# A change to a kernel

A Trainium2 kernel in Tile for eight cores. Each change is traced through the code before it is run; then its result is given, and at the end why.

## The inputs

From the reference program:

~~~python
D_MODEL = 1024
BATCH = 1
SEQ = 512
DEPTH = 2
HEAD_DIM = 64
EPS = 1e-6
N_BRANCH = 3
CONV_WIDTH = D_MODEL
CONV_KERNEL = 31
RET_HEADS = 4
RET_QK_DIM = D_MODEL // RET_HEADS
RET_V_DIM = 2 * RET_QK_DIM
RET_CHUNK = 128
RET_THETA = 10000.0
ATTN_HEADS = D_MODEL // HEAD_DIM
ATTN_KV_HEADS = 4
ATTN_WINDOW = 128
ATTN_BLOCK = 128
ROPE_THETA = 500000.0
ROPE_DIM = HEAD_DIM // 4
IN_SPLITS = (
    2 * CONV_WIDTH,
    CONV_WIDTH,
    RET_HEADS * RET_QK_DIM,
    RET_HEADS * RET_QK_DIM,
    RET_HEADS * RET_V_DIM,
    RET_HEADS * RET_V_DIM,
    ATTN_HEADS * HEAD_DIM,
    ATTN_KV_HEADS * HEAD_DIM,
    ATTN_KV_HEADS * HEAD_DIM,
    ATTN_HEADS * HEAD_DIM,
    N_BRANCH * D_MODEL,
)
IN_WIDTH = sum(IN_SPLITS)
kernel_name = 'hybrid_conv_retention_swa_encoder'
_drawn_inputs = setup_float32
def setup_float32(seed: int = 0) -> dict:
    key = jax.random.key(0)
    ks = jax.random.split(key, 18)
    nrm = jax.random.normal
    f32 = jnp.float32
    ret_base = jnp.log(-jnp.log1p(-(2.0 ** (-5.0 - jnp.arange(RET_HEADS, dtype=f32)))))
    return {
        'x': nrm(ks[0], (BATCH, SEQ, D_MODEL), f32),
        'norm_g': 1.0 + 0.02 * nrm(ks[1], (DEPTH, D_MODEL), f32),
        'w_in': nrm(ks[2], (DEPTH, D_MODEL, IN_WIDTH), f32) * D_MODEL ** -0.5,
        'b_gate': 0.1 * nrm(ks[3], (DEPTH, N_BRANCH * D_MODEL), f32),
        'conv_dw': nrm(ks[4], (DEPTH, CONV_KERNEL, CONV_WIDTH), f32) * CONV_KERNEL ** -0.5,
        'conv_b': 0.02 * nrm(ks[5], (DEPTH, CONV_WIDTH), f32),
        'conv_ln_g': 1.0 + 0.02 * nrm(ks[6], (DEPTH, CONV_WIDTH), f32),
        'conv_ln_b': 0.02 * nrm(ks[7], (DEPTH, CONV_WIDTH), f32),
        'ret_decay': ret_base + 0.05 * nrm(ks[8], (DEPTH, 2, RET_HEADS), f32),
        'q_norm_g': 1.0 + 0.02 * nrm(ks[9], (DEPTH, HEAD_DIM), f32),
        'k_norm_g': 1.0 + 0.02 * nrm(ks[10], (DEPTH, HEAD_DIM), f32),
        'attn_sink': 0.5 * nrm(ks[11], (DEPTH, ATTN_HEADS), f32),
        'w_conv_out': nrm(ks[12], (DEPTH, CONV_WIDTH, D_MODEL), f32) * CONV_WIDTH ** -0.5,
        'w_ret_out': nrm(ks[13], (DEPTH, RET_HEADS * RET_V_DIM, D_MODEL), f32) * (RET_HEADS * RET_V_DIM) ** -0.5,
        'w_attn_out': nrm(ks[14], (DEPTH, ATTN_HEADS * HEAD_DIM, D_MODEL), f32) * (ATTN_HEADS * HEAD_DIM) ** -0.5,
        'w_out': nrm(ks[15], (DEPTH, D_MODEL, D_MODEL), f32) * D_MODEL ** -0.5,
    }
def setup_float32(seed=0):
    import zlib
    import numpy as np
    out = dict(_drawn_inputs(seed))
    spreads = {}
    factors = {'b_gate': 2.757,
     'conv_b': 5.323,
     'conv_ln_g': 8.0,
     'conv_ln_b': 8.0,
     'q_norm_g': 8.0,
     'k_norm_g': 8.0,
     'attn_sink': 8.0}
    for name, (base, spread) in spreads.items():
        noise = np.random.default_rng([zlib.crc32(name.encode()), seed]).standard_normal(out[name].shape)
        drawn = base * np.exp(spread * noise) if base else spread * noise
        out[name] = __import__('jax').numpy.asarray(drawn.astype(out[name].dtype))
    for name, factor in factors.items():
        out[name] = (out[name] * factor).astype(out[name].dtype)
    return out
def setup_inputs():
    return {k: jnp.asarray(v).astype(jnp.bfloat16) for k, v in setup_float32(0).items()}
~~~

## The kernel

This version passes the check below. Parts that the changes do not touch are left out, as marked.

~~~python
import math
from contextlib import nullcontext
import numpy as np
import ml_dtypes
from concourse import mybir
import concourse.bass as bass
from concourse.kernels.custom_comms.operand import DstId, remote_transfer
from concourse.kernels.custom_comms.subchip_allgather import NODE, plan
from concourse.libnrt import PhysicalAddress
A = mybir.AluOpType
AF = mybir.ActivationFunctionType
AX = mybir.AxisListType
BF = mybir.dt.bfloat16
F32 = mybir.dt.float32
EPS = 1e-6
OFF = dict(a=0, b=1024, cg=2048, rq=3072, rk=4096, rv=5120, rg=7168, aq=9216, ak=10240, av=10496, ag=10752, gl=11776)
def input_shard_spec():
    return {}
def _consts():
    bf = ml_dtypes.bfloat16
    ident = np.eye(128, dtype=np.float32)
    pos = np.arange(512, dtype=np.float32)
# ... lines 23 to 42 left out
    i32 = np.tile(np.eye(32, dtype=np.float32), (4, 1))
    return dict(taps=taps.reshape(62, 288).astype(bf), i32=i32.astype(bf), ident=ident.astype(bf), rcs=np.stack([rcos, rsin], 1).astype(bf), arope=arope.astype(np.float32),
                mask=mask.astype(bf), wsel=w.reshape(8, 32))
def kernel(tc, ins, outs):
    nc = tc.nc
    out = outs[0]
    G = [list(range(8))]
    C = {k: nc.inline_tensor(v, name="tbl_" + k) for k, v in _consts().items()}
# ... lines 51 to 57 left out
    def pair_exchange(dst, src, tag):
        with tc.collective(replica_groups=G, shared_outs=[dst], sems=1, stream=tag) as cc:
            for arm in tc.SwitchCoreId([mybir.EngineType.Pool], n=arms):
                me = plan(2, arm.node_id_4 & 1)[arm.pa.phys]
                moves = []
                for w in me.writes:
                    pa = PhysicalAddress.from_phys(w.dst)
                    moves.append(remote_transfer(dst_ids=[DstId(rid=pa.rid, pnc=pa.pnc)], dma_engine_mask=w.engines,
                                                 remote_sem=cc.sems[0].sem, src=src, dst=dst[:, me.rank]))
                cc.remote_dma_fused(moves)
            return cc.wait_inc(cc.sems[0], 16, acquire=[dst]).ins
    def exchange(dst, src, tag, **pat):
        with tc.collective(replica_groups=G, shared_outs=[dst], sems=1, stream=tag) as cc:
            (recv,) = cc.sems
            inc = cc.remote_dma_broadcast_einops(dst, src, remote_sem=recv, **pat)
            sent = nc.cur_bb.bb.instructions[-1]
            cc.wait_inc(recv, inc, acquire=[dst])
        return sent
    with tc.sbuf_pool(name="const", bufs=1) as cp, tc.sbuf_pool(name="wgt", bufs=1) as wp, \
            tc.sbuf_pool(name="act", bufs=1) as ap, tc.sbuf_pool(name="tmp", bufs=2) as tp, \
            tc.psum_pool(name="mm", bufs=6) as mm, tc.psum_pool(name="tr", bufs=2) as tr, \
            tc.manual_schedule(engines={mybir.EngineType.PE, mybir.EngineType.SP}):
        warm = cp.tile([128, 1], F32, name="warm")
        nc.vector.memset(warm[:], 0.0)
        nc.scalar.activation(out=warm[:], in_=warm[:], func=AF.Sqrt)
        rels = ap.tile([128, 2, 896], F32, name="rels", tag="rall0")
        rel, relp = rels[:, 0, :], rels[:, 1, :]
        nc.gpsimd.iota(rel, pattern=[[1, 896]], base=-384, channel_multiplier=-1, allow_small_or_imprecise_dtypes=True)
        nc.vector.tensor_scalar(out=relp, in0=rel, scalar1=0.0, scalar2=None, op0=A.max)
        split = nc.vector.tensor_scalar(out=rel, in0=rel, scalar1=0.0, scalar2=None, op0=A.min).ins
        xt = ap.tile([128, 4, 1024], BF, name="xt", tag="call")
        ident = cp.tile([128, 128], BF, name="ident")
        ng = cp.tile([16, 128], BF, name="ng")
        V = cp.tile([72, 128], BF, name="V")
        own = bass.ds(pid * 128, 128)
        nc.scalar.dma_start(out=ident[:], in_=C["ident"][:, :])
        nc.scalar.dma_start(out=ng[:], in_=ins["norm_g"][:, :].rearrange("l (k p) -> (l k) p", p=128))
        for rb in range(2):
            (nc.sync if rb % 2 == 0 else nc.scalar).dma_start(out=xt[:, rb, :], in_=ins["x"][0, rb * 128:(rb + 1) * 128, :])
        rcs = cp.tile([128, 2, 512], BF, name="rcs")
        arope = cp.tile([128, 4, 32], F32, name="arope")
        qkg = cp.tile([128, 2, 2, 64], BF, name="qkg")
        i32 = cp.tile([128, 32], BF, name="i32")
        rdec = cp.tile([128, 2, 2], BF, name="rdec")
        sinkb = cp.tile([128, 2, 2], BF, name="sinkb")
        mask = cp.tile([128, 384], BF, name="mask")
        cbrow = cp.tile([128, 2, 128], BF, name="cbrow")
        wsel = cp.tile([128, 8, 4], F32, name="wsel")
        xo = ap.tile([64, 1024], BF, name="xo", tag="xo")
        nc.gpsimd.dma_start(out=rdec[:], in_=ins["ret_decay"][:, :, bass.ds(halfg, 1)].rearrange("l t o -> (l t) o").unsqueeze(0).to_broadcast([128, 4, 1]).rearrange("p (l t) o -> p l (t o)", l=2))
        nc.gpsimd.dma_start(out=sinkb[:], in_=ins["attn_sink"][:, bass.ds(pidg * 2, 2)].unsqueeze(0).to_broadcast([128, 2, 2]))
        nc.gpsimd.dma_start(out=qkg[:, :, 0, :], in_=ins["q_norm_g"][:, :].unsqueeze(0).to_broadcast([128, 2, 64]))
        nc.gpsimd.dma_start(out=qkg[:, :, 1, :], in_=ins["k_norm_g"][:, :].unsqueeze(0).to_broadcast([128, 2, 64]))
        nc.gpsimd.dma_start(out=i32[:], in_=C["i32"][:, :])
        shift = cp.tile([62, 4, 72], BF, name="shift")
        nc.gpsimd.dma_start(out=shift[:].rearrange("p j n -> p (j n)"), in_=C["taps"][:, :])
        nc.gpsimd.dma_start(out=arope[:], in_=C["arope"][:, :, :])
        nc.gpsimd.dma_start(out=cbrow[:], in_=ins["conv_b"][:, bass.ds(pidg * 128, 128)].unsqueeze(0).to_broadcast([128, 2, 128]))
        nc.gpsimd.dma_start(out=wsel[:].rearrange("p a b -> p (a b)"), in_=C["wsel"][bass.ds(pidg, 1), :].to_broadcast([128, 32]))
        for u in range(2):
            nc.gpsimd.dma_start(out=xo[32 * u:32 * u + 32, :], in_=ins["x"][0, bass.ds(pidg * 32 + 256 * u, 32), :])
        LNG = 62
        def seg(l, dst, off, width, sel):
            nc.sync.dma_start(out=dst, in_=ins["w_in"][l][:, bass.ds(sel * width + off, width)].rearrange("(k p) c -> p k c", p=128))
        def wtile(shape, name, after=None):
            t = wp.tile(shape, BF, name=name)
            if after is not None:
                nc.vector.tensor_copy(out=t[0:1, 0, 0:1], in_=after)
            return t
        def load_v(l, W, after=None):
            W["early"] = wtile([128, 8, 1024], "w_early", after)
            W["vqkv"] = W["early"][:, :, 0:512]
            seg(l, W["vqkv"][:, :, 0:256], OFF["rv"], 256, pid)
        def load_qkv(l, W):
            seg(l, W["vqkv"][:, :, 256:384], OFF["aq"], 128, pid)
            seg(l, W["vqkv"][:, :, 384:448], OFF["ak"], 64, half)
            seg(l, W["vqkv"][:, :, 448:512], OFF["av"], 64, half)
        def load_r(l, W, after=None):
            W["r"] = W["early"][:, :, 512:768]
            if after is not None:
                nc.vector.tensor_copy(out=W["r"][0:1, 0, 0:1], in_=after)
            nc.sync.dma_start(out=W["r"], in_=ins["w_in"][l][:, bass.ds(roff + OFF["rq"], 256)].rearrange("(k p) c -> p k c", p=128))
        def load_ba(l, W):
            W["b"], W["a"] = W["early"][:, :, 768:896], W["early"][:, :, 896:1024]
            seg(l, W["b"], OFF["b"], 128, pid)
            seg(l, W["a"], OFF["a"], 128, pid)
        LATE = dict(ag=(OFF["ag"], 128), cg=(OFF["cg"], 128), rg=(OFF["rg"], 256), gl0=(OFF["gl"], 128), gl1=(OFF["gl"] + 1024, 128), gl2=(OFF["gl"] + 2048, 128))
        OUTS = dict(attn=("w_attn_out", 8), conv=("w_conv_out", 8), ret=("w_ret_out", 16))
        def load(l, W, names, after=None):
            for n in names:
                if n in LATE:
                    W[n] = wtile([128, 8, LATE[n][1]], "w_" + n, after)
                    seg(l, W[n][:], *LATE[n], pid)
                elif n in OUTS:
                    W[n] = wtile([128, OUTS[n][1], 128], "wo_" + n, after)
                    nc.sync.dma_start(out=W[n][:], in_=ins[OUTS[n][0]][l, :, bass.ds(pid * 128, 128)].rearrange("(k p) c -> p k c", p=128))
                else:
                    W[n] = wtile([128, 8, 1024], "wo_out", after)
                    nc.sync.dma_start(out=W[n][:], in_=ins["w_out"][l].rearrange("(k p) c -> p k c", p=128))
                after = None
        W = {}
        load_v(0, W)
        for rb in range(2, 4):
            nc.sync.dma_start(out=xt[:, rb, :], in_=ins["x"][0, rb * 128:(rb + 1) * 128, :])
        load_r(0, W)
        nc.sync.dma_start(out=V[0:62, :], in_=ins["conv_dw"][:, :, :].rearrange("l k c -> (l k) c")[:, own])
        nc.sync.dma_start(out=V[62:64, :], in_=ins["conv_ln_g"][:, own])
        nc.sync.dma_start(out=V[64:66, :], in_=ins["conv_ln_b"][:, own])
        nc.sync.dma_start(out=V[66:72, :], in_=ins["b_gate"][:, :].rearrange("l (b d) -> (l b) d", b=3)[:, own])
        load_qkv(0, W)
        nc.sync.dma_start(out=rcs[:], in_=C["rcs"][:, :, :])
# ... lines 169 to 171 left out
        epsb = cp.tile([128, 1], F32, name="epsb")
        nc.vector.memset(epsb[:], EPS)
        onesm = cp.tile([128, 512], BF, name="onesm")
        nc.vector.memset(onesm[:], 1.0)
        def keep_clock(n):
            ps = mm.tile([128, 512], F32, name="mmp")
            for _ in range(n):
                nc.tensor.matmul(ps[:], onesm[:, 0:128], onesm[:], start=True, stop=True)
        keep_clock(4)
        def rsqrt(y, x, n, p=128):
            i = tp.tile([128, 32], mybir.dt.int32, name="rsi")
            t = tp.tile([128, 32], F32, name="rst")
            nc.vector.tensor_scalar(out=i[0:p, 0:n], in0=x.bitcast(mybir.dt.int32), scalar1=1, scalar2=None, op0=A.logical_shift_right)
            nc.vector.tensor_scalar(out=y.bitcast(mybir.dt.int32), in0=i[0:p, 0:n], scalar1=-1.0, scalar2=float(0x5f1ffff9), op0=A.mult, op1=A.add)
            for c, d in ((0.703952253, 0.703952253 * 2.38924456), (0.5, 1.5)):
                nc.vector.scalar_tensor_tensor(out=t[0:p, 0:n], in0=y, scalar=-c, in1=y, op0=A.mult, op1=A.mult)
                nc.vector.tensor_tensor(out=t[0:p, 0:n], in0=t[0:p, 0:n], in1=x, op=A.mult)
                nc.vector.scalar_tensor_tensor(out=y, in0=t[0:p, 0:n], scalar=d, in1=y, op0=A.add, op1=A.mult)
        gps = tr.tile([128, 2, 512], BF, name="trp")
        nc.tensor.transpose(gps[:, 0, 0:16], ng[:], ident[0:16, 0:16])
        VG = cp.tile([128, 16], F32, name="VG")
        with tc.issue_after(split):
            nc.vector.tensor_copy(out=VG[:], in_=gps[:, 0, 0:16])
        hT = ap.tile([128, 8, 512], BF, name="hT", tag="hT")
        ss0 = cp.tile([128, 4], F32, name="ss0")
        rs0 = cp.tile([128, 4], F32, name="rs0")
        keep_clock(7)
        last_root = None
        def square(rb):
            r1 = slice(rb, rb + 1)
            sq = tp.tile([128, 1024], BF, name="sq", tag="sq")
            if rb % 2 == 0:
                nc.scalar.activation(out=sq[:], in_=xt[:, rb, :], func=AF.Square, accum_out=ss0[:, r1])
            else:
                nc.vector.tensor_tensor_reduce(out=sq[:], in0=xt[:, rb, :], in1=xt[:, rb, :], scale=1.0, scalar=0.0, op0=A.mult, op1=A.add,
                                               accum_out=ss0[:, r1])
        raw = ap.tile([128, 8, 512], BF, name="raw", tag="aall")
        rsb = cp.tile([128, 512], BF, name="rsb")
        rows = [None] * 4
        rv = ap.tile([128, 4, 256], BF, name="rv")
        def turn(rb):
            ps = tr.tile([128, 2, 512], BF, name="trp")
            psv = ps[:].rearrange("p a (b r) -> p (a b) r", b=4)
            for k in range(8):
                nc.tensor.transpose(psv[:, k, :], xt[:, rb, k * 128:(k + 1) * 128], ident[:])
            rs_ = slice(rb * 128, (rb + 1) * 128)
            for k in range(4):
                nc.scalar.activation(out=raw[:, k, rs_], in_=psv[:, k, :], func=AF.Copy, scale=VG[:, k:k + 1])
            nc.vector.tensor_tensor(out=raw[:, 4:8, rs_], in0=psv[:, 4:8, :], in1=VG[:, 4:8].unsqueeze(2).to_broadcast([128, 4, 128]), op=A.mult)
        def root(rb):
            r1 = slice(rb, rb + 1)
            last = nc.scalar.activation(out=ss0[:, r1], in_=ss0[:, r1], func=AF.Sqrt, scale=1.0 / 1024, bias=epsb[:]).ins
            nc.vector.reciprocal(out=rs0[:, r1], in_=ss0[:, r1])
            dg = tp.tile([128, 128], BF, name="dg")
            nc.vector.tensor_scalar(out=dg[:], in0=ident[:], scalar1=rs0[:, r1], scalar2=None, op0=A.mult)
            return dg, last
        def row_v(W, rb):
            rows[rb] = mm.tile([128, 512], F32, name="mmp")
            for k in range(8):
                nc.tensor.matmul(rows[rb][:, 0:256], raw[:, k, rb * 128:(rb + 1) * 128], W["vqkv"][:, k, 0:256], start=(k == 0), stop=(k == 7))
            nc.scalar.activation(out=rv[:, rb, :], in_=rows[rb][:, 0:256], func=AF.Copy, scale=rs0[:, rb:rb + 1])
        def norm(rb, dg):
            rs_ = slice(rb * 128, (rb + 1) * 128)
            ps = mm.tile([128, 512], F32, name="mmp")
            nc.tensor.matmul(ps[:, 0:128], onesm[:, 0:128], dg[:], start=True, stop=True)
            nc.scalar.copy(out=rsb[:, rs_], in_=ps[:, 0:128])
            return nc.vector.tensor_tensor(out=hT[:, :, rs_], in0=raw[:, :, rs_], in1=rsb[:, rs_].unsqueeze(1).to_broadcast([128, 8, 128]), op=A.mult).ins
        turn(0)
        keep_clock(2)
        square(0)
        turn(1)
        square(1)
        dg0, _ = root(0)
        row_v(W, 0)
        turn(2)
        norm(0, dg0)
        square(2)
        dg1, _ = root(1)
        row_v(W, 1)
        turn(3)
        norm(1, dg1)
        square(3)
        dg2, _ = root(2)
        row_v(W, 2)
        norm(2, dg2)
        dg3, last_root = root(3)
        row_v(W, 3)
        last_xs = norm(3, dg3)
        VH = cp.tile([128, 10], F32, name="VH")
        def channel_vectors():
            vps = tr.tile([128, 2, 512], BF, name="trp")
            nc.tensor.transpose(vps[:, 0, 0:72], V[:, :], ident[0:72, 0:72])
            nc.vector.tensor_copy(out=VH[:, 0:4], in_=vps[:, 0, LNG:LNG + 4])
            nc.vector.tensor_scalar(out=VH[:, 4:10], in0=vps[:, 0, LNG + 4:72], scalar1=0.5, scalar2=None, op0=A.mult)
        def constants():
            K = {}
            K["qkgf"] = cp.tile([128, 2, 3, 64], F32, name="qkgf")
            for h in range(2):
                nc.vector.tensor_copy(out=K["qkgf"][:, :, h, :], in_=qkg[:, :, 0, :])
            nc.vector.tensor_scalar(out=K["qkgf"][:, :, 2, :], in0=qkg[:, :, 1, :], scalar1=-0.125, scalar2=None, op0=A.mult)
            K["sinkf"] = cp.tile([128, 2, 2], F32, name="sinkf")
            nc.vector.tensor_copy(out=K["sinkf"][:], in_=sinkb[:])
            K["nsink"] = cp.tile([128, 2, 2], F32, name="nsink")
            nc.vector.tensor_scalar(out=K["nsink"][:], in0=sinkb[:], scalar1=-1.0, scalar2=None, op0=A.mult)
            return K
        def make_bands():
            lg = cp.tile([128, 2, 2], F32, name="lg")
            nc.scalar.activation(out=lg[:], in_=rdec[:], func=AF.Exp)
            nlgf = cp.tile([128, 2], F32, name="nlgf")
            nc.vector.tensor_scalar(out=nlgf[:], in0=lg[:, :, 0], scalar1=-1.0, scalar2=None, op0=A.mult)
            m16 = cp.tile([128, 1], F32, name="m16")
            nc.gpsimd.memset(m16[:], -math.log(16.0))
            ex = ap.tile([128, 4, 896], BF, name="bandex", tag="rall1")
            def product(l):
                nc.scalar.activation(out=ex[:, 2 * l, :], in_=relp, func=AF.Exp, scale=nlgf[:, l:l + 1], bias=m16[:])
                nc.scalar.activation(out=ex[:, 2 * l + 1, :], in_=rel, func=AF.Exp, scale=lg[:, l, 1:2])
                bnd = cp.tile([128, 896], BF, name=f"band{l}")
                nc.gpsimd.tensor_tensor(out=bnd[:], in0=ex[:, 2 * l, :], in1=ex[:, 2 * l + 1, :], op=A.mult)
                return bnd
            return product
        def make_taps():
            ps = mm.tile([128, 512], F32, name="mmp")
            for j in range(4):
                for g in range(4):
                    nc.tensor.matmul(ps[32 * j:32 * j + 32, g * 72:(g + 1) * 72], V[0:62, 32 * g:32 * g + 32], shift[:, j, :], start=True, stop=True)
            Q = cp.tile([128, 4, 2, 9, 4], BF, name="tapQ")
            nc.scalar.copy(out=Q[:].rearrange("p g l m s -> p (g l m s)"), in_=ps[:, 0:288])
            return Q
        def new_diag(l, after=None):
            D = cp.tile([128, 4, 9, 128], BF, name=f"diag{l}", tag="diag")
            if after is not None:
                nc.vector.tensor_copy(out=D[0:1, :, 0, 0], in_=after)
            return D
        def fill_diag(l, D, Q, gs):
            for g in gs:
                nc.gpsimd.tensor_tensor(out=D[:, g].rearrange("p m (s c) -> p (m s) c", c=32),
                                        in0=Q[:, g, l].rearrange("p m s -> p (m s)").unsqueeze(2).to_broadcast([128, 36, 32]),
                                        in1=i32[:].unsqueeze(1).to_broadcast([128, 36, 32]), op=A.mult)
        V4 = cp.tile([128, 4, 136], BF, name="V4")
        nc.gpsimd.memset(V4[:], 0.0)
        with tc.issue_after(last_xs):
            K = constants()
        diag = []
        xT = None
        for l in range(2):
            def colproj(w, c0=0):
                ps = mm.tile([128, 512], F32, name="mmp")
                for k in range(8):
                    nc.tensor.matmul(ps[:], w[:, k, c0:c0 + 128], hT[:, k, :], start=(k == 0), stop=(k == 7))
                return ps
            if l == 1:
                rv = ap.tile([128, 4, 256], BF, name="rv")
            aqk = ap.tile([128, 4, 192], F32, name="aqk")
            av = ap.tile([128, 4, 64], BF, name="av")
            qn = ap.tile([128, 4, 256], BF, name="qn")
            qn4 = qn[:].rearrange("p b (h d) -> p b h d", d=64)
            av4 = aqk[:].rearrange("p b (h d) -> p b h d", d=64)
            def attn_norm(u):
                b = slice(2 * u, 2 * u + 2)
                sqk = tp.tile([128, 2, 192], F32, name="sqk")
                nc.vector.tensor_tensor(out=sqk[:], in0=aqk[:, b], in1=aqk[:, b], op=A.mult)
                sa = tp.tile([128, 6], F32, name="sa")
                nc.vector.tensor_reduce(out=sa[:], in_=sqk[:].rearrange("p b (h d) -> p (b h) d", d=64), op=A.add, axis=AX.X)
                nc.vector.tensor_scalar(out=sa[:], in0=sa[:], scalar1=1.0 / 64, scalar2=EPS, op0=A.mult, op1=A.add)
                ra = tp.tile([128, 6], F32, name="ra")
                rsqrt(ra[:], sa[:], 6)
                nc.vector.tensor_tensor(out=aqk[:, b], in0=aqk[:, b], in1=K["qkgf"][:, l].rearrange("p h d -> p (h d)").unsqueeze(1).to_broadcast([128, 2, 192]), op=A.mult)
                r1 = tp.tile([128, 2, 3, 16], F32, name="r1")
                r2 = tp.tile([128, 2, 3, 16], F32, name="r2")
                def rope(lo, hi):
                    return arope[:, b, lo:hi].unsqueeze(2).to_broadcast([128, 2, 3, hi - lo])
                def norm(w):
                    return ra[:].rearrange("p (b h) -> p b h", h=3).unsqueeze(3).to_broadcast([128, 2, 3, w])
                nc.vector.tensor_tensor(out=r1[:], in0=av4[:, b, :, 0:16], in1=rope(0, 16), op=A.mult)
                nc.vector.tensor_tensor(out=r2[:, :, :, 0:8], in0=av4[:, b, :, 8:16], in1=rope(16, 24), op=A.mult)
                nc.vector.tensor_tensor(out=r2[:, :, :, 8:16], in0=av4[:, b, :, 0:8], in1=rope(24, 32), op=A.mult)
                nc.vector.tensor_tensor(out=av4[:, b, :, 0:16], in0=r1[:], in1=r2[:], op=A.add)
                nc.vector.tensor_tensor(out=qn4[:, b, 0:3, :], in0=av4[:, b], in1=norm(64), op=A.mult)
                nc.scalar.copy(out=qn[:, b, 192:256], in_=qn[:, b, 128:192])
            rt = ap.tile([128, 2, 512], BF, name="rt")
            def ret_qk():
                p1 = colproj(W["r"], 0)
                p2 = colproj(W["r"], 128)
                q = tp.tile([128, 2, 512], BF, name="qraw")
                nc.scalar.copy(out=q[:, 0, :], in_=p1[:])
                nc.scalar.copy(out=q[:, 1, :], in_=p2[:])
                m1 = tp.tile([128, 2, 512], BF, name="m1", tag="sq")
                m2 = tp.tile([128, 2, 512], BF, name="m2", tag="xs")
                nc.vector.tensor_tensor(out=m1[:, 0, :], in0=q[:, 0, :], in1=rcs[:, 0, :], op=A.mult)
                nc.vector.tensor_tensor(out=m2[:, 1, :], in0=q[:, 0, :], in1=rcs[:, 1, :], op=A.mult)
                nc.vector.tensor_tensor(out=m1[:, 1, :], in0=q[:, 1, :], in1=rcs[:, 0, :], op=A.mult)
                nc.vector.tensor_tensor(out=m2[:, 0, :], in0=q[:, 1, :], in1=rcs[:, 1, :], op=A.mult)
                nc.vector.tensor_tensor(out=rt[:, 0, :], in0=m1[:, 0, :], in1=m2[:, 0, :], op=A.subtract)
                nc.vector.tensor_tensor(out=rt[:, 1, :], in0=m1[:, 1, :], in1=m2[:, 1, :], op=A.add)
            if l == 0:
                channel_vectors()
                Q = make_taps()
                diag.append(new_diag(0))
                fill_diag(0, diag[0], Q, range(2))
                ret_qk()
                with tc.issue_after(last_root):
                    band_product = make_bands()
                    band = [band_product(0)]
            for rb in range(4):
                rs_ = slice(rb * 128, (rb + 1) * 128)
                if l == 0:
                    ps, c0 = rows[rb], 256
                else:
                    ps, c0 = mm.tile([128, 512], F32, name="mmp"), 0
                for k in range(8):
                    nc.tensor.matmul(ps[:, c0:512], hT[:, k, rs_], W["vqkv"][:, k, c0:512], start=(k == 0), stop=(k == 7))
                nc.vector.tensor_copy(out=aqk[:, rb, :], in_=ps[:, 256:448])
                if l == 1:
# ... lines 385 to 390 left out
            qk = ap.tile([128, 2, 1024], BF, name="qk")
            arrival = pair_exchange(qk[:], rt[:].rearrange("p t f -> p (t f)"), f"q_{l}")
            load(l, W, ("out", "gl0", "gl1", "attn") + (("conv", "ret") if l == 0 else ()), after=rt[0:1, 1, 511:512])
            if l == 0:
                with tc.issue_after(arrival):
                    fill_diag(0, diag[0], Q, range(2, 4))
            pb = colproj(W["b"])
            tb = tp.tile([128, 512], BF, name="tanh")
            last_act = nc.scalar.activation(out=tb[:], in_=pb[:], func=AF.Tanh, scale=0.5).ins
            if l == 0:
                with tc.issue_after(last_act):
                    band.append(band_product(1))
            pa = colproj(W["a"])
            vd = tp.tile([128, 4, 128], BF, name="vd")
            nc.vector.scalar_tensor_tensor(out=vd[:].rearrange("p j t -> p t j"), in0=tb[:].rearrange("p (t j) -> p t j", j=4), scalar=1.0,
# ... lines 406 to 415 left out
            def silu(ps, name):
                g = ap.tile([128, 512], BF, name=name)
                with tc.issue_after(last_exp[0]), tc.issue_after(last_exp[1]):
                    nc.scalar.activation(out=g[:], in_=ps[:], func=AF.Silu)
                return g
            gl = {}
            def branch_gate(b):
                ps = colproj(W[f"gl{b}"])
                t = ap.tile([128, 512], BF, name=f"gl{b}")
                nc.scalar.activation(out=t[:], in_=ps[:], func=AF.Tanh, scale=0.5, bias=VH[:, 4 + 3 * l + b:5 + 3 * l + b])
                gl[b] = t
            nmx = tp.tile([128, 8], F32, name="nmx")
            sm = tp.tile([128, 8], F32, name="sm")
            es = tp.tile([128, 8], F32, name="es")
            rec = tp.tile([128, 8], F32, name="rec")
            pp = {}
            def window(nb):
                ks, ke = max(0, nb - 1) * 128, min(4, nb + 2) * 128
                return ks, ke - ks, ks - (nb - 1) * 128
            def scores(h, nb):
                c = h * 4 + nb
                ks, n, wo = window(nb)
                ps = mm.tile([128, 512], F32, name="mmp")
                nc.tensor.matmul(ps[:, 0:n], qkT[64 * h:64 * h + 64, 0, nb * 128:(nb + 1) * 128], qkT[64 * h:64 * h + 64, 1, ks:ks + n],
                                 start=True, stop=True)
                s = tp.tile([128, 384], F32, name="sc")
                nc.vector.tensor_tensor_reduce(out=s[:, 0:n], in0=ps[:, 0:n], in1=mask[:, wo:wo + n], scale=1.0,
                                               scalar=K["nsink"][:, l, h:h + 1], op0=A.add, op1=A.min, accum_out=nmx[:, c:c + 1])
                p = ap.tile([128, 384], BF, name=f"p{c}")
                last = nc.scalar.activation(out=p[:, 0:n], in_=s[:, 0:n], func=AF.Exp, scale=-1.0, bias=nmx[:, c:c + 1], accum_out=sm[:, c:c + 1]).ins
                pp[c] = p
                return last
            def softmax_sum(h):
                cs = slice(4 * h, 4 * h + 4)
                last = nc.scalar.activation(out=es[:, cs], in_=nmx[:, cs], func=AF.Exp, bias=K["sinkf"][:, l, h:h + 1]).ins
                nc.vector.tensor_tensor(out=sm[:, cs], in0=sm[:, cs], in1=es[:, cs], op=A.add)
                nc.vector.reciprocal(out=rec[:, cs], in_=sm[:, cs])
                return last
            sT = ap.tile([128, 4, 512], BF, name="sT", tag="sT")
            def ret_scores(jb):
                ps = mm.tile([128, 512], F32, name="mmp")
                for t in range(2):
                    nc.tensor.matmul(ps[:], qk[:, 1, t * 512 + jb * 128:t * 512 + (jb + 1) * 128], qk[:, 0, t * 512:(t + 1) * 512], start=(t == 0), stop=(t == 1))
                nc.vector.tensor_tensor(out=sT[:, jb, :], in0=ps[:], in1=band[l][:, 384 - jb * 128:896 - jb * 128], op=A.mult)
            for jb in range(2):
                ret_scores(jb)
            branch_gate(2)
            tps = tr.tile([128, 2, 512], BF, name="trp")
            for rb in range(4):
                nc.tensor.transpose(tps[:, 0, rb * 128:(rb + 1) * 128], qn[:, rb, 0:128], ident[:])
                nc.tensor.transpose(tps[:, 1, rb * 128:(rb + 1) * 128], qn[:, rb, 128:256], ident[:])
            qkT = ap.tile([128, 2, 512], BF, name="qkT")
            nc.scalar.copy(out=qkT[:], in_=tps[:]).ins
            for jb in range(2, 4):
                ret_scores(jb)
# ... lines 471 to 473 left out
            yb = tp.tile([128, 512], BF, name="yb", tag="vd")
            yps = mm.tile([128, 512], F32, name="mmp")
            for g in range(4):
                for m in range(9):
                    nc.tensor.matmul(yps[:, g * 128:(g + 1) * 128], diag[l][:, g, m, :], V4[:, g, m:m + 128], start=(m == 0), stop=(m == 8))
                if g % 2:
                    with tc.issue_after(sink0):
                        scores(1, g - 1)
                        last_p = scores(1, g)
# ... lines 483 to 485 left out
            stat = ap.tile([128, 4, 4], F32, name="stat")
            ytp = tr.tile([128, 2, 512], BF, name="trp")
            for g in range(4):
                nc.tensor.transpose(ytp[:, 0, g * 128:(g + 1) * 128], yb[:, g * 128:(g + 1) * 128], ident[:])
            yr = ap.tile([128, 4, 128], BF, name="yr")
            nc.vector.tensor_tensor(out=yr[:].rearrange("p s (g c) -> p g s c", g=4), in0=ytp[:, 0, :].rearrange("p (g s c) -> p g s c", g=4, s=4),
                                    in1=cbrow[:, l, :].rearrange("p (g c) -> p g c", g=4).unsqueeze(2).to_broadcast([128, 4, 4, 32]), op=A.add)
            for rb in range(4):
                bs = tp.tile([128, 6], F32, name="bs")
                nc.vector.bn_stats(out=bs[:], in_=yr[:, rb, :])
                nc.vector.bn_aggr(out=stat[:, rb, 0:2], in_=bs[:])
            ro = ap.tile([128, 4, 256], BF, name="ro")
            for b2 in range(2):
                ps = mm.tile([128, 512], F32, name="mmp")
                for r in range(2):
                    rb, c = 2 * b2 + r, slice(256 * r, 256 * r + 256)
                    for jb in range(4):
                        nc.tensor.matmul(ps[:, c], sT[:, jb, rb * 128:(rb + 1) * 128], rv[:, jb, :], start=(jb == 0), stop=(jb == 3))
                for r in range(2):
                    rb, c = 2 * b2 + r, slice(256 * r, 256 * r + 256)
                    bs = tp.tile([128, 6], F32, name="bs")
                    nc.vector.bn_stats(out=bs[:], in_=ps[:, c])
                    last_stat = nc.vector.bn_aggr(out=stat[:, rb, 2:4], in_=bs[:]).ins
                nc.scalar.copy(out=ro[:, 2 * b2:2 * b2 + 2, :].rearrange("p b v -> p (b v)"), in_=ps[:])
            sall = ap.tile([128, 8, 16], F32, name="sall")
# ... lines 511 to 520 left out
            def pv(h, nb):
                c = h * 4 + nb
                ks, n, _ = window(nb)
                pn = tp.tile([128, 384], BF, name="pn")
                nc.vector.tensor_scalar(out=pn[:, 0:n], in0=pp[c][:, 0:n], scalar1=rec[:, c:c + 1], scalar2=None, op0=A.mult)
                pps = tr.tile([128, 2, 512], BF, name="trp")
                for kb in range(n // 128):
                    nc.tensor.transpose(pps[:, 0, kb * 128:(kb + 1) * 128], pn[:, kb * 128:(kb + 1) * 128], ident[:])
                pt = tp.tile([128, 384], BF, name="pt")
                nc.scalar.copy(out=pt[:, 0:n], in_=pps[:, 0, 0:n])
                def mul():
                    for kb in range(n // 128):
                        nc.tensor.matmul(oT[64 * h:64 * h + 64, nb * 128:(nb + 1) * 128], av[:, ks // 128 + kb, :], pt[:, kb * 128:(kb + 1) * 128],
                                         start=(kb == 0), stop=(kb == n // 128 - 1), skip_group_check=True)
                return mul
            oT = mm.tile([128, 512], F32, name="mmp")
            prev, rgt = None, []
            def row_gate(ps, i, u=0):
                rb = 2 * u + i // 2
                for k in range(4 * (i % 2), 4 * (i % 2) + 4):
                    nc.tensor.matmul(ps[:, i // 2 * 256:i // 2 * 256 + 256], hT[:, k, rb * 128:(rb + 1) * 128], W["rg"][:, k, :], start=(k == 0), stop=(k == 7))
            for c in range(8):
                if c % 4 == 0:
                    rps_ = mm.tile([128, 512], F32, name="mmp")
                if c == 2:
                    sv = sall[:].rearrange("p r (b s) -> p r b s", s=4)
                    wv = wsel[:].unsqueeze(2).to_broadcast([128, 8, 4, 4])
                    t0 = tp.tile([128, 8, 4, 4], F32, name="cmb0")
                    mom = tp.tile([128, 4, 4], F32, name="mom")
                    first = nc.vector.tensor_tensor(out=t0[:], in0=sv, in1=wv, op=A.mult).ins
                    nc.vector.tensor_reduce(out=mom[:], in_=t0[:].rearrange("p r b s -> p b s r"), op=A.add, axis=AX.X)
                    sv2 = sall[:].rearrange("p r (b t s) -> p r (b t) s", t=2, s=2)
                    mom2 = mom[:].rearrange("p b (t s) -> p (b t) s", s=2)
                    dv = tp.tile([128, 8, 8], F32, name="cmb1")
# ... lines 555 to 559 left out
                    vs = tp.tile([128, 8], F32, name="vs")
                    nc.vector.tensor_reduce(out=vs[:], in_=dv[:].rearrange("p r c -> p c r"), op=A.add, axis=AX.X)
                    nc.vector.scalar_tensor_tensor(out=vs[:], in0=vs[:], scalar=EPS, in1=mom2[:, :, 1], op0=A.add, op1=A.add)
                    rstd = tp.tile([128, 8], F32, name="rstd")
                    rsqrt(rstd[:], vs[:], 8)
                    nmr = tp.tile([128, 8], F32, name="nmr")
                    first_free = nc.vector.scalar_tensor_tensor(out=nmr[:], in0=mom2[:, :, 0], scalar=-1.0, in1=rstd[:], op0=A.mult, op1=A.mult).ins
                with (tc.issue_after(first) if c >= 4 else nullcontext()):
                    nxt = pv(c // 4, c % 4)
                if c < 4:
                    for k in (2 * c, 2 * c + 1):
                        nc.tensor.matmul(rps_[:], W["ag"][:, k, :], hT[:, k, :], start=(k == 0), stop=(k == 7))
                else:
                    row_gate(rps_, c - 4)
# ... lines 574 to 580 left out
            aact = ap.tile([128, 512], BF, name="aact")
            nc.vector.tensor_tensor(out=aact[:], in0=oT[:], in1=agt[:], op=A.mult)
            aall = ap.tile([128, 8, 512], BF, name="aall", tag="aall")
            exchange(aall[:], aact[:], f"a_{l}", repeat="R p f -> S p R f")
            cps = tr.tile([128, 2, 512], BF, name="trp")
            for rb in range(4):
                yn = ap.tile([128, 128], BF, name=f"yn{rb}")
                nc.vector.tensor_scalar(out=yn[:], in0=yr[:, rb, :], scalar1=mom[:, rb, 0:1], scalar2=rstd[:, 2 * rb:2 * rb + 1],
                                        op0=A.subtract, op1=A.mult)
                nc.tensor.transpose(cps[:, 0, rb * 128:(rb + 1) * 128], yn[:], ident[:])
            lng, lnb = VH[:, l:l + 1], VH[:, 2 + l:3 + l]
            cu = tp.tile([128, 512], BF, name="cu")
            with tc.issue_after(last_exp[0]), tc.issue_after(last_exp[1]):
                nc.scalar.activation(out=cu[:], in_=cps[:, 0, :], func=AF.Silu, scale=lng, bias=lnb)
            cgt = silu(colproj(W["cg"]), "cgt")
            cact = ap.tile([128, 512], BF, name="cact")
            nc.vector.tensor_tensor(out=cact[:].rearrange("p (t s) -> p s t", s=4), in0=cu[:].rearrange("p (s t) -> p s t", s=4),
                                    in1=cgt[:].rearrange("p (t s) -> p s t", s=4), op=A.mult)
            call = ap.tile([128, 8, 512], BF, name="call", tag="call")
            sent_c = exchange(call[:], cact[:], f"c_{l}", repeat="R p f -> S p R f")
            rall = [ap.tile([128, 8, 512], BF, name=f"rall{u}", tag=f"rall{u}") for u in range(2)]
            for u in range(2):
                rps = tr.tile([128, 2, 512], BF, name="trp")
                for r in range(2):
                    rb = 2 * u + r
                    rn = ap.tile([128, 256], BF, name=f"rn{rb}")
# ... lines 607 to 612 left out
                    for t in range(2):
                        nc.tensor.transpose(rps[:, 0, t * 256 + r * 128:t * 256 + (r + 1) * 128], rn[:, t * 128:(t + 1) * 128], ident[:])
                ract = ap.tile([128, 512], BF, name=f"ract{u}")
                (nc.vector.tensor_copy if u == 0 else nc.scalar.copy)(out=ract[:], in_=rps[:, 0, :])
                with tc.issue_after(sent_c):
                    exchange(rall[u][:], ract[:], f"r{u}_{l}", repeat="R p f -> S p R f")
                if u == 0:
                    rps_ = mm.tile([128, 512], F32, name="mmp")
# ... lines 621 to 625 left out
            if l == 0:
                xps = tr.tile([128, 2, 512], BF, name="trp")
                for k in range(8):
                    nc.tensor.transpose(xps[:, 0, k * 64:(k + 1) * 64], xo[:, k * 128:(k + 1) * 128], ident[0:64, 0:64])
                xT = ap.tile([128, 2, 8, 32], BF, name="xT0")
                nc.scalar.copy(out=xT[:].rearrange("p u k r -> p k u r"), in_=xps[:, 0, :].rearrange("p (k u r) -> p k u r", u=2, r=32))
                xn = ap.tile([128, 2, 8, 32], F32, name="xT1")
                hn = ap.tile([128, 8, 512], BF, name="hT2", tag="hT")
            def proj(w, src, kk, g, name, u):
                us = slice(256 * u, 256 * u + 256)
                ps = mm.tile([128, 512], F32, name="mmp")
                for k in range(kk):
                    nc.tensor.matmul(ps[:, 0:256], w[:, k, :], src(k), start=(k == 0), stop=(k == kk - 1))
                m = tp.tile([128, 256], BF, name=name)
                nc.vector.scalar_tensor_tensor(out=m[:], in0=g[:, us], scalar=1.0, in1=ps[:, 0:256], op0=A.add, op1=A.mult)
                return m
            def merge_ac(u):
                us = slice(256 * u, 256 * u + 256)
                ma = proj(W["attn"], lambda k: aall[:, k, us], 8, gl[2], "mga", u)
                mc = proj(W["conv"], lambda k: call[:, k, us], 8, gl[0], "mgc", u)
                nc.vector.tensor_tensor(out=ma[:], in0=ma[:], in1=mc[:], op=A.add)
                return ma
            def merge(u, ma):
                mr = proj(W["ret"], lambda k: rall[u][:, k // 2, (k % 2) * 256:(k % 2) * 256 + 256], 16, gl[1], "mgr", u)
                mg = ap.tile([128, 256], BF, name=f"mg{u}")
                nc.vector.tensor_tensor(out=mg[:], in0=ma[:], in1=mr[:], op=A.add)
                mrow = ap.tile([128, 8, 32], BF, name=f"mrow{u}")
                exchange(mrow[:], mg[:].rearrange("p (s f) -> p s f", s=8), f"m{u}_{l}", rearrange="R p S f -> S p R f")
                return mrow, mg
            def out_mm(u, mrow, split=8, between={}):
                ops = []
                for c in range(8):
                    if c in between:
                        between[c](ops)
                    if c % split == 0:
                        ops.append(mm.tile([128, 512], F32, name="mmp"))
                    for k in range(8):
                        nc.tensor.matmul(ops[-1][:, c % split * 32:(c % split + 1) * 32], W["out"][:, k, c * 128:(c + 1) * 128], mrow[:, k, :], start=(k == 0), stop=(k == 7))
                return ops
            def next_h(u, ops):
                xu = xn[:, u].rearrange("p k c -> p (k c)")
                nc.vector.scalar_tensor_tensor(out=xu, in0=ops[:, 0:256], scalar=0.5, in1=xT[:, u].rearrange("p k c -> p (k c)"), op0=A.mult, op1=A.add)
                sq = tp.tile([128, 256], BF, name="sqx")
                nc.scalar.activation(out=sq[:], in_=xu, func=AF.Square)
                xg = tp.tile([128, 8, 32], F32, name="xg", tag="xs")
                nc.vector.tensor_tensor(out=xg[:], in0=xn[:, u], in1=VG[:, 8:16].unsqueeze(2).to_broadcast([128, 8, 32]), op=A.mult)
                def rest():
                    if u == 1:
                        keep_clock(4)
                    sps = mm.tile([128, 512], F32, name="mmp")
                    for k in range(8):
                        nc.tensor.matmul(sps[:, 0:32], onesm[:, 0:128], sq[:, k * 32:(k + 1) * 32], start=(k == 0), stop=(k == 7))
                    ms = tp.tile([128, 32], F32, name="ms1")
                    nc.scalar.activation(out=ms[:], in_=sps[:, 0:32], func=AF.Sqrt, scale=1.0 / 1024, bias=epsb[:])
                    if u == 1:
                        nc.scalar.activation(out=warm[0:1], in_=ms[0:1, 0:1], func=AF.Exp)
                    rs = tp.tile([128, 32], F32, name="rs1")
                    nc.vector.reciprocal(out=rs[:], in_=ms[:])
                    hm = ap.tile([128, 8, 32], BF, name=f"hm{u}")
# ... lines 685 to 687 left out
            def finish(u):
                us = slice(32 * u, 32 * u + 32)
                xb = [tp.tile([128, 128], BF, name=f"xb{t}") for t in range(2)]
                def add(t, ops, at):
                    nc.vector.scalar_tensor_tensor(out=xb[t][:], in0=ops[:, at:at + 128], scalar=0.5,
                                                   in1=xT[:, u, 4 * t:4 * t + 4].rearrange("p k c -> p (k c)"), op0=A.mult, op1=A.add)
                def turn(t):
                    fps = tr.tile([128, 2, 512], BF, name="trp")
                    for k in range(4):
                        nc.tensor.transpose(fps[0:32, 0, k * 128:(k + 1) * 128], xb[t][:, k * 32:(k + 1) * 32], ident[:])
                    (nc.scalar.copy if t == 0 else nc.vector.tensor_copy)(out=xf[us, t, :], in_=fps[0:32, 0, :])
                def send(t):
                    turn(t)
                    cs = slice(512 * t, 512 * t + 512)
                    return exchange(fin[us, :, cs], xf[us, t, :], f"f{u}{t}_{l}", repeat="R p f -> S p R f")
                def store(t, eng):
                    cs = slice(512 * t, 512 * t + 512)
                    eng.dma_start(out=out[0, 256 * u:256 * u + 256, cs].rearrange("(r p) d -> p r d", p=32), in_=fin[us, :, cs])
                return add, send, store
            if l == 1:
                xf = ap.tile([64, 2, 512], BF, name="xf", tag="xo")
                fin = wp.tile([64, 8, 1024], BF, name="fin", tag="w_early")
# ... lines 710 to 731 left out
            if l == 0:
                hT = hn
                W = Wn
# ... lines 735 to 737 left out
~~~

## The check

Each version is built for the chip and then run in the instruction-level simulator with its race detector on. The run must end, and the outputs must be finite and agree with the reference within bounds. A version can fail by a data race, a semaphore race, a deadlock, NaN or inf, wrong values, a read of memory that it has not written, or a refusal by the build. The simulator fills memory that was never written with NaN and refuses most reads of bytes that still belong to an earlier tile. Tile gives a tile its slot at its first write; tiles of one tag take their slots in the order in which the code first writes them, while other ready work may be reordered; a deadlock over slots is found when the kernel is built.

## Change 1, to the kernel above

~~~diff
--- before.py
+++ after.py
@@ -191,7 +191,7 @@
         nc.tensor.transpose(gps[:, 0, 0:16], ng[:], ident[0:16, 0:16])
         VG = cp.tile([128, 16], F32, name="VG")
         with tc.issue_after(split):
-            nc.vector.tensor_copy(out=VG[:], in_=gps[:, 0, 0:16])
+            first_copy = nc.vector.tensor_copy(out=VG[:], in_=gps[:, 0, 0:16]).ins
         hT = ap.tile([128, 8, 512], BF, name="hT", tag="hT")
         ss0 = cp.tile([128, 4], F32, name="ss0")
         rs0 = cp.tile([128, 4], F32, name="rs0")
@@ -200,7 +200,7 @@
         def square(rb):
             r1 = slice(rb, rb + 1)
             sq = tp.tile([128, 1024], BF, name="sq", tag="sq")
-            if rb % 2 == 0:
+            if rb in (0, 3):
                 nc.scalar.activation(out=sq[:], in_=xt[:, rb, :], func=AF.Square, accum_out=ss0[:, r1])
             else:
                 nc.vector.tensor_tensor_reduce(out=sq[:], in0=xt[:, rb, :], in1=xt[:, rb, :], scale=1.0, scalar=0.0, op0=A.mult, op1=A.add,
@@ -229,6 +229,7 @@
             rows[rb] = mm.tile([128, 512], F32, name="mmp")
             for k in range(8):
                 nc.tensor.matmul(rows[rb][:, 0:256], raw[:, k, rb * 128:(rb + 1) * 128], W["vqkv"][:, k, 0:256], start=(k == 0), stop=(k == 7))
+        def take_v(rb):
             nc.scalar.activation(out=rv[:, rb, :], in_=rows[rb][:, 0:256], func=AF.Copy, scale=rs0[:, rb:rb + 1])
         def norm(rb, dg):
             rs_ = slice(rb * 128, (rb + 1) * 128)
@@ -236,27 +237,32 @@
             nc.tensor.matmul(ps[:, 0:128], onesm[:, 0:128], dg[:], start=True, stop=True)
             nc.scalar.copy(out=rsb[:, rs_], in_=ps[:, 0:128])
             return nc.vector.tensor_tensor(out=hT[:, :, rs_], in0=raw[:, :, rs_], in1=rsb[:, rs_].unsqueeze(1).to_broadcast([128, 8, 128]), op=A.mult).ins
-        turn(0)
-        keep_clock(2)
-        square(0)
-        turn(1)
-        square(1)
-        dg0, _ = root(0)
-        row_v(W, 0)
-        turn(2)
-        norm(0, dg0)
-        square(2)
-        dg1, _ = root(1)
-        row_v(W, 1)
-        turn(3)
-        norm(1, dg1)
-        square(3)
-        dg2, _ = root(2)
-        row_v(W, 2)
-        norm(2, dg2)
-        dg3, last_root = root(3)
-        row_v(W, 3)
-        last_xs = norm(3, dg3)
+        with tc.issue_after(first_copy), tc.manual_schedule(engines={mybir.EngineType.DVE, mybir.EngineType.Activation}):
+            square(0)
+            turn(0)
+            keep_clock(2)
+            dg0, _ = root(0)
+            turn(1)
+            square(1)
+            row_v(W, 0)
+            norm(0, dg0)
+            dg1, _ = root(1)
+            turn(2)
+            row_v(W, 1)
+            take_v(0)
+            norm(1, dg1)
+            square(2)
+            turn(3)
+            row_v(W, 2)
+            take_v(1)
+            square(3)
+            dg2, _ = root(2)
+            norm(2, dg2)
+            row_v(W, 3)
+            dg3, last_root = root(3)
+            take_v(2)
+            last_xs = norm(3, dg3)
+            take_v(3)
         VH = cp.tile([128, 10], F32, name="VH")
         def channel_vectors():
             vps = tr.tile([128, 2, 512], BF, name="trp")
@@ -350,8 +356,12 @@
                 nc.scalar.copy(out=qn[:, b, 192:256], in_=qn[:, b, 128:192])
             rt = ap.tile([128, 2, 512], BF, name="rt")
             def ret_qk():
-                p1 = colproj(W["r"], 0)
-                p2 = colproj(W["r"], 128)
+                p1, p2 = (mm.tile([128, 512], F32, name="mmp") for _ in range(2))
+                for u in range(2):
+                    us = slice(256 * u, 256 * u + 256)
+                    for ps, c0 in ((p1, 0), (p2, 128)):
+                        for k in range(8):
+                            nc.tensor.matmul(ps[:, us], W["r"][:, k, c0:c0 + 128], hT[:, k, us], start=(k == 0), stop=(k == 7))
                 q = tp.tile([128, 2, 512], BF, name="qraw")
                 nc.scalar.copy(out=q[:, 0, :], in_=p1[:])
                 nc.scalar.copy(out=q[:, 1, :], in_=p2[:])
~~~

### Trace

1. The hunks, in order.
 - Hunk 1: names the DVE copy that fills `VG` from `gps` as `first_copy`.
 - Hunk 2: `square(3)` moves from DVE to ACT. `square(0)` stays on ACT, `square(2)` moves to DVE, and `square(1)` stays. Tag `sq` (2 bufs) and `ss0` columns are touched.
 - Hunk 3: `row_v` keeps its matmuls, and its ACT read of `rows[rb]` into `rv` becomes `take_v(rb)`.
 - Hunk 4: the opening sequence is reordered under `issue_after(first_copy)` and a manual order for DVE and ACT. It touches tags `trp` (2), `mmp` (6), `dg` (2) and `sq` (2).
 - Hunk 5: `ret_qk` writes `p1` and `p2` in halves of 256 columns, in two `mmp` banks.

2. Hunk 1. Does `.ins` change the operation? The same form is used for `split`, which is passed to `issue_after`. `first_copy` waits for the transpose into `gps` (PE, needing `ng` and `ident` DMAs) and follows `split`, which needs the GpSimd iota and the earlier DVE read of `rel`. Nothing in the new block feeds either of these, so a NoSync edge from the block's DVE instructions to `first_copy` points strictly backwards. No loop can form there.

3. Hunk 2. Who writes each `ss0` column before `root`? `square(0)` gives column 0 on ACT, `square(1)` and `square(2)` give columns 1 and 2 on DVE, and `square(3)` gives column 3 on ACT. Roots come after their squares: `square(0)`…`root(0)`; `square(1)`…`root(1)`; `square(2)`…`root(2)`; `square(3)`…`root(3)`. Both forms read bf16 SBUF and write an fp32 `[128,1]` accumulator, which each engine may do. In the one-partition-column layout, the row sum of squares is the same quantity on either engine, up to rounding. Square, Copy and Sqrt are ordinary ACT functions whose table loads the compiler places. All four columns have a writer.

4. Hunk 3. Is every `rv` block still written, with its scale ready? `take_v(0)`, `(1)`, `(2)`, `(3)` are all called. `rs0` columns come from `root(0)`, `root(1)`, `root(2)`, `root(3)`, each earlier in code: `dg2, _ = root(2)` precedes `take_v(2)`, and `dg3, last_root = root(3)` precedes `take_v(3)`. `rows[rb]` is set by `row_v` before each. Later PE writes `ps[:, c0:512]` with `c0 = 256` in the same bank, and these come after `take_v` in code, so Tile's same-bank tracking orders PE after the ACT read. The later `start` clears bits, not data (the Trainium skill's PSUM page), and columns 0:256 have been read by then anyway.

5. Hunk 4, the three queues.
 - PE: turn0, keep, turn1, rows0, norm0, turn2, rows1, norm1, turn3, rows2, norm2, rows3, norm3.
 - ACT: square0, turn0 scalings, sqrt0, turn1, `rsb` 0, sqrt1, turn2, take0, `rsb` 1, turn3, take1, square3, sqrt2, `rsb` 2, sqrt3, take2, `rsb` 3, take3.
 - DVE: turn0, recip0, dg0, turn1, square1, hT0, recip1, dg1, turn2, hT1, square2, turn3, recip2, dg2, hT2, recip3, dg3, hT3.

 Can these orders wait on each other in a ring? All follow one code order, and each data dependence goes from earlier to later in it. For the middle trip, sqrt1 on ACT needs square1 on DVE, which sits behind turn1's multiply and dg0, and dg0 needs sqrt0, already ahead on ACT. `rsb` 1 needs the norm1 matmul, which needs dg1, then recip1, then sqrt1, all earlier. For the last trip, norm3 needs dg3, recip3, sqrt3 and square3, and square3 precedes sqrt2 on ACT and needs only `xt`. The data edges close acyclically.

6. Slots in the block. `trp`: `gps` and turn0 fill both slots. turn1 needs `gps` released by `first_copy`, which precedes every block DVE instruction. turn2 needs turn0's ACT and DVE readers, and turn3 needs turn1's, all earlier in code. `mmp`: the keep_clock tiles have no reader and free on PE's own completion. The four rows stay live until the `rb` loop. With rows0 to rows2 held, norm2 takes a fourth slot, rows3 a fifth, norm3 a sixth, at most six even if norm2 is unreleased; norm2's release is the earlier `rsb` copy in any case. `dg2` reuses dg0's slot after the norm0 matmul. `sq`: square2 reuses square0's slot, square3 reuses square1's. Each release precedes the claim in code.

7. Do readers of `hT`, `raw` and `rsb` see written bytes? turn0 writes `raw[:, 0:8, 0:128]` (four k on ACT, four on DVE) before rows0 and norm0 read it; likewise each later block. `rsb[:, rs_]` is written by its ACT copy before its multiply. `VG[:, k:k+1]` is written by `first_copy`; ACT's read is a data dependence that Tile signals. `epsb` and `onesm` are set by DVE memsets traced earlier, outside the block and free of dependence on it. ACT now waits in `take_v(0)` for weights; those come from SP DMAs issued by `load_v`, with no wait on ACT. Lines 169 to 171 are left out. The bytes all have owners.

8. `last_root` and `last_xs`. `last_root` is still sqrt3; `make_bands` places its ACT instructions after it. Take2, `rsb` 3 and take3 may mix with those exponentials, but Copy needs nothing from them. `last_xs` is hT3 on DVE, and `constants` follows it. Neither anchor depends on what it precedes.

9. The inner manual order names DVE and ACT only. Is PE's order lost if the inner setting replaces the outer? The Trainium skill does not say. If PE were reordered there, Tile would still insert all data waits, and first-write order per tag would hold, so correctness would rest on the same acyclic code order.

10. Hunk 5. `p1, p2` are two `mmp` tiles with explicit names. First trip: u = 0, `p1` columns 0:256 over k = 0..7, then `p2` columns 0:256. Last: u = 1, `p1` and then `p2`, columns 256:512. Does the second `start` in a bank spoil the first half? The first group has ended, with its k = 7 issued; the Trainium skill's PSUM page says `first_mm` clears bits over the 2 KiB bank and leaves data. No later matmul touches 0:256, so the halves survive. Each output is 256 fp32, or 1 KiB, within one bank. All 512 columns are written before the ACT copies of `p1[:]` and `p2[:]`. In layer 0, `hT[:, k, 0:256]` comes from norm0 and norm1, the rest from norm2 and norm3.

11. Slots for hunk 5: rows hold four, `make_taps` one, `p1` the sixth. `p2` waits for the taps tile, whose ACT copy into `Q` depends only on PE work already issued and the earlier `V` and `shift` loads. `m1` (tag `sq`) waits for square2's or square3's tile, freed at its own completion. No wait turns back.

12. Weighing. No fault follows from the printed lines. The riskiest new access is `take_v` reading `rows[rb]` late while six `mmp` slots serve four held rows; it closes because each `take_v` precedes the second write of its bank in code and each `rsb` copy frees its norm tile first. The nested manual order is the residual unknown. The forecast is a pass.

Verdict before the run: it passes the check (chance of passing: 86 in 100).

### Result

The version passed the check.

## Why change 1 passed

A near version read memory that it had not written, or went out of bounds:

~~~text
concourse.bass_interp.WorkerFailure: Worker process crashed during simulation: 1 (exit code 1), 2 (exit code 1), 3 (exit code 1), 4 (exit code 1), 5 (exit code 1), 6 (exit code 1), 7 (exit code 1), 8 (exit code 1)
Worker 1 raised RuntimeError: Attempt to read data for sbuf tensor rs0_194 (id: 33) accessed memory that's uninitialized
(The other workers' errors are in this exception's `raised`, and on stderr.)
~~~

From that version to this one:

~~~diff
--- before.py
+++ after.py
@@ -230,4 +230,5 @@
             for k in range(8):
                 nc.tensor.matmul(rows[rb][:, 0:256], raw[:, k, rb * 128:(rb + 1) * 128], W["vqkv"][:, k, 0:256], start=(k == 0), stop=(k == 7))
+        def take_v(rb):
             nc.scalar.activation(out=rv[:, rb, :], in_=rows[rb][:, 0:256], func=AF.Copy, scale=rs0[:, rb:rb + 1])
         def norm(rb, dg):
@@ -249,8 +250,10 @@
             turn(2)
             row_v(W, 1)
+            take_v(0)
             norm(1, dg1)
             square(2)
             turn(3)
             row_v(W, 2)
+            take_v(1)
             square(3)
             dg2, _ = root(2)
@@ -258,5 +261,7 @@
             row_v(W, 3)
             dg3, last_root = root(3)
+            take_v(2)
             last_xs = norm(3, dg3)
+            take_v(3)
         VH = cp.tile([128, 10], F32, name="VH")
         def channel_vectors():
~~~

The easiest break was the per-partition `scale=rs0[:, rb:rb + 1]` in the ACT copy into `rv`. Only `root(rb)` writes that column, with `nc.vector.reciprocal(out=rs0[:, r1], in_=ss0[:, r1])`. Tile tracks dependencies by access history, so a read traced before its write gets no wait for that write.

In the near version the copy still stood inside `row_v`. There `row_v(W, 2)` precedes `dg2, _ = root(2)`, and `row_v(W, 3)` precedes `dg3, last_root = root(3)`, so columns 2 and 3 were read before anything wrote them. The message names `rs0_194` as uninitialized; it gives no column, but the first bad read is likely column 2. Columns 0 and 1 were safe, since `root(0)` and `root(1)` precede `row_v(W, 0)` and `row_v(W, 1)`.

This version splits the copy off with `def take_v(rb):` and calls `take_v(2)` and `take_v(3)` after their roots. The matmuls in `row_v` do not use `rs0`, so they may run early. Each `take_v` also precedes the `rb` loop that writes `ps[:, c0:512]` in the same bank. The deciding rule comes from the code's order and the message.

On a chip. No chip run of this version is shown, and a pass in the simulator leaves that open.

The trace in hindsight. The forecast was right. Step 4 decided it: it asked whether the scale is ready and placed every `root` ahead of its `take_v`. Step 12 ranks the late read of `rows[rb]` as the riskiest access; the near run points to the `rs0` column instead, which step 4 had already closed.

The recount agrees: four held rows plus two norm tiles make six `mmp` slots, and the ACT and DVE lists of step 5 match the code.

Step 7 leaves lines 169 to 171 unseen, and step 9 rests on a guess about the nested manual order. The pass settles that the order builds and runs without deadlock; it does not show which engines keep manual order.

To carry over. When matmuls are moved ahead of the statistic that scales their result, check that the copy taking that statistic as its `scale` is traced after the write of exactly that column, for every trip.
